# A change to a kernel

A Trainium2 kernel in Tile. Each change is traced through the code before it is run; then its result is given, and at the end why.

## The inputs

From the reference program:

~~~python
D_MODEL = 1024
BATCH = 1
SEQ = 1024
DEPTH = 2
RG_WIDTH = D_MODEL // 2
RG_BLOCKS = 8
RG_BLOCK = RG_WIDTH // RG_BLOCKS
CONV_WIDTH = 4
RG_C = 8.0
GLA_HEADS = 4
GLA_VDIM = D_MODEL // 2
GLA_KDIM = GLA_VDIM // 2
GLA_HK = GLA_KDIM // GLA_HEADS
GLA_HV = GLA_VDIM // GLA_HEADS
GLA_LOWRANK = 16
GLA_GATE_TAU = 16.0
GLA_CHUNK = 64
EVEN_IN = 2 * RG_WIDTH + 2 * GLA_KDIM + 2 * GLA_VDIM + GLA_LOWRANK
MIX_WIDTH = RG_WIDTH + GLA_VDIM
FOX_HEADS = 16
FOX_HD = D_MODEL // FOX_HEADS
FOX_BLOCK = 128
ODD_IN = 4 * D_MODEL + FOX_HEADS
D_FF = 4 * D_MODEL
N_EVEN = (DEPTH + 1) // 2
N_ODD = DEPTH // 2
ALPHA = (2 * DEPTH) ** 0.25
BETA = (8 * DEPTH) ** -0.25
LN_EPS = 1e-5
RMS_EPS = 1e-6
DEPTH_2 = 1
D_MIX = D_MODEL
D_A = D_MIX // 2
D_B = D_MIX - D_A
HEADS_A = 4
HEAD_DIM_A = D_A // HEADS_A
HEADS_B = 8
CHUNK = 128
CONV_B_WIDTH = 31
D_FF_2 = 2816
CONV_F_WIDTH = 3
D_IN = 2 * D_A + 2 * D_B
DEEPNORM_ALPHA = (2.0 * DEPTH_2) ** 0.25
_first_inputs = second_inputs
def setup_inputs(seed=0):
    out = dict(first_inputs(seed))
    for name, value in second_inputs(seed + 1).items():
        if name != "x":
            out[name + "_2"] = value
    return out
def setup_inputs(seed=0):
    import zlib
    import numpy as np
    out = dict(_drawn_inputs(seed))
    spreads = {}
    factors = {'ev_conv_b': 2.803,
     'ev_rg_ba': 44.453,
     'ev_rg_bx': 31.743,
     'ev_gla_w_up': 2.748,
     'ev_gla_b_up': 8.0,
     'ev_gla_norm_g': 6.141,
     'od_b_f': 32.28,
     'od_q_norm_g': 8.0,
     'od_k_norm_g': 8.0,
     'mlp_b1': 3.722,
     'mlp_b2': 2.675,
     'ln1_g_2': 2.69}
    for name, (base, spread) in spreads.items():
        noise = np.random.default_rng([zlib.crc32(name.encode()), seed]).standard_normal(out[name].shape)
        drawn = base * np.exp(spread * noise) if base else spread * noise
        out[name] = __import__('jax').numpy.asarray(drawn.astype(out[name].dtype))
    for name, factor in factors.items():
        out[name] = (out[name] * factor).astype(out[name].dtype)
    return out
~~~

## The kernel

This version passes the check below. Parts that the changes do not touch are left out, as marked.

~~~python
from contextlib import ExitStack
import numpy as np
import concourse.bass as bass
import concourse.tile as tile
from concourse import mybir
from concourse._compat import with_exitstack
F32 = mybir.dt.float32
F32R = mybir.dt.float32r
I32 = mybir.dt.int32
AF = mybir.ActivationFunctionType
ALU = mybir.AluOpType
AX = mybir.AxisListType
ALPHA = 4.0 ** 0.25
ALPHA2 = 2.0 ** 0.25
# ... lines 15 to 19 left out
    def add(name, n):
        for i in range(n):
            idx[name, i] = len(idx)
# ... lines 23 to 38 left out
_UNITS = _unit_index()
# ... lines 40 to 55 left out
def _layout(inp):
# ... lines 57 to 106 left out
    lng, lnb = a["ln_g"].reshape(4, 1024), a["ln_b"].reshape(4, 1024)
# ... lines 108 to 131 left out
class _Weights:
# ... lines 133 to 138 left out
    def load(self, upto, force=False):
        k = self.k
        while self.nd < min(upto, len(self.plan), self.ns + self.look):
            u = self.plan[self.nd]
            if "src" in u and not force and u["mix"] not in self.written:
                return
            if u.get("direct"):
                self.nd += 1
                continue
            t = k.t4("st")
            assert "key" in u or u["mix"] in self.written
            src = k.w_ap[_UNITS[u["key"]]] if "key" in u else u["src"]()
            k.nc.sync.dma_start(out=t, in_=src)
            self.stage[self.nd] = t
            self.nd += 1
            self.gate(self.nd - 2)
    def gate(self, i):
        u = self.plan[i] if i in self.stage else {}
        if "gate" in u and u["gate"]() is not None and i not in self.gated:
            st = self.stage[i]
            self.k.nc.gpsimd.tensor_tensor(out=st, in0=st, in1=u["gate"](), op=ALU.mult)
            self.gated.add(i)
    def split(self, upto, soft=False, lo=None):
        k, nc = self.k, self.k.nc
        while self.ns < min(upto, len(self.plan)):
            i = self.ns
            u = self.plan[i]
            if soft and ("dst" in u or "src" in u or u.get("direct") or u.get("gate", lambda: 1)() is None):
                return
            self.load(i + 1, True)
            self.load(i + 3)
            if u.get("direct"):
                self.ns += 1
                continue
            self.gate(i)
            assert "gate" not in u or i in self.gated
            st = self.stage.pop(i)
            if "dst" in u:
                d = u["dst"]()
            else:
                d = k.w8.tile([128, 2, 1024], F32R, tag="w8", name="wu")
            nc.scalar.copy(d[:, 0, :], st)
            eng = lo or nc.vector
            eng.tensor_tensor(out=d[:, 1, :], in0=st, in1=d[:, 0, :].bitcast(F32), op=ALU.subtract)
            self.done[i] = d
            self.ns += 1
            self.load(i + 4)
# ... lines 186 to 207 left out
def tile_net(ctx: ExitStack, tc: tile.TileContext, x, wts, ada, adag, cols, rows, sfm, rgw, wup, wsp, out):
# ... lines 209 to 215 left out
    t4 = ctx.enter_context(tc.tile_pool(name="t4", bufs=_T4))
    psp = ctx.enter_context(tc.tile_pool(name="psp", bufs=3, space=PS))
    pbp = ctx.enter_context(tc.tile_pool(name="pbp", bufs=2, space=PS))
    drm = ctx.enter_context(tc.tile_pool(name="drm", bufs=1, space=bass.MemoryType.DRAM))
    act, dve, pool, pe = nc.scalar, nc.vector, nc.gpsimd, _Pe(nc.tensor)
    def T4(name="t"):
        return t4.tile([128, 1024], F32, tag="t4", name=name)
    k.t4 = T4
    def W8(name="w", shape=(128, 2, 1024), dt=F32R):
        return w8.tile(list(shape), dt, tag="w8", name=name)
# ... lines 226 to 238 left out
        return psp.tile([128, 1024], F32, tag="ps", name=name)
    def PB(name="pb"):
        return pbp.tile([128, 512], F32, tag="pb", name=name)
# ... lines 242 to 255 left out
    d_h = drm.tile([14, 7, 128, 512], F32, name="d_h")
# ... lines 257 to 286 left out
        for _ in range(3):
# ... lines 288 to 294 left out
    gate_row = {}
    mixw = {}
    st = _K()
    st.direct = {}
# ... lines 299 to 302 left out
    def part(layer, units, name, p, gate, direct=()):
# ... lines 304 to 354 left out
    ws = _Weights(k, plan)
    st.written = ws.written
    bgq = []
    def bg(n=1):
        for _ in range(n):
            if bgq:
                try:
                    next(bgq[0])
                except StopIteration:
                    bgq.pop(0)
    def split(dst, src, eng_hi=None, eng_lo=None):
        (eng_hi or act.copy)(dst[:, 0, :], src)
        tt(dst[:, 1, :], src, dst[:, 0, :].bitcast(F32), SUB, eng_lo)
# ... lines 368 to 376 left out
        for _ in g:
# ... lines 378 to 386 left out
        ps = PSUM()
# ... lines 388 to 394 left out
        ps = PSUM()
        n = len(hs)
        for dh in range(2):
# ... lines 398 to 455 left out
        pb = PB()
# ... lines 457 to 462 left out
    def boundary(hs, wsx, xres, G, B, keys, evacs, spill=None, ops=None):
# ... lines 464 to 474 left out
        for t in range(8):
# ... lines 476 to 478 left out
            sums = last_sums(hs, wsx, t)
# ... lines 480 to 518 left out
        for c, _ in enumerate(fm_mms(pss[0], w[0], uT, 1)):
# ... lines 520 to 528 left out
    def load_gate(s):
        g = T4("gate")
        pool.dma_start(out=g, in_=d_gate[s:s + 1, :].to_broadcast([128, 1024]))
        gate_row[s] = g
    def xrows(alpha, gname, bname, extra, gr=None, cr=None):
# ... lines 534 to 547 left out
    def xprime(xres, alpha, gname, bname, extra):
        gr, cr = xrows(alpha, gname, bname, extra)
# ... lines 550 to 556 left out
    def tick(n=1):
        for s in list(sides):
            s[1] -= n
            while s[1] <= 0:
# ... lines 561 to 568 left out
    def drain(*gens):
        while any(not gens or s[0] in gens for s in sides):
            tick()
    def side(g):
        sides.append([g, 0])
        return g
    def fm_g(key, uT, evac, ahead=1, pre=None, mid=None, fl=3):
        w = ws.get(key, ahead=ahead)
        if pre:
            pre()
        ps = PSUM()
        for i, _ in enumerate(fm_mms(ps, w, uT, 0)):
# ... lines 581 to 585 left out
        for _ in fm_mms(ps, w, uT, 1):
            yield 1
        pend.append(lambda: evac(ps))
    def fm_last_g(keys, uT, evacs, pre=None, mid=None):
        w = [ws.get(key, ahead=1 - i) for i, key in enumerate(keys)]
        if pre:
            pre()
        ps = [PSUM() for _ in keys]
        for h in range(2):
            for i in range(2):
                for j, _ in enumerate(fm_mms(ps[i], w[i], uT, h)):
# ... lines 597 to 601 left out
                if h:
                    pend.append(lambda i=i: evacs[i](ps[i]))
    def tm_g(key, uT, evac, ahead=1, fl=9, bias=None):
        wa, wb = ws.get(key, n=2, ahead=ahead)
        for q in range(2):
# ... lines 607 to 625 left out
            pend.append(lambda ps=ps, q=q: evac(ps, 4 * q))
    def ada_sums(acc, s, g, pb=None):
        pb = pb or PB()
# ... lines 629 to 638 left out
    def ada_side(jobs, step, room=None):
        def load(s, g, q):
            t = T4("sta")
            if g < 4:
                nc.sync.dma_start(out=t, in_=ada[s, g, q])
            else:
                nc.sync.dma_start(out=t.rearrange("p (j n) -> p j n", j=2),
                                  in_=adag[s, 2 * q:2 * q + 2, :, (g - 4) * 512:(g - 3) * 512].rearrange("j p n -> p j n"))
            return t
        todo = [(s, g, q) for s, g in jobs for q in range(4)]
        nxt = load(*todo[0])
        yield step
        for i, (s, g, q) in enumerate(todo):
            t = nxt
            for j in range(2):
                ada_acc(aacc, t[:, j * 512:(j + 1) * 512], 2 * q + j)
            if i + 1 < len(todo):
                nxt = load(*todo[i + 1])
            yield step
            if q < 3:
                continue
            while room and not room():
                yield step
            if g < 4:
                ada_sums(aacc, s, g, None if room else PSUM())
            else:
                pb = PSUM()[:, 0:512]
                pe.matmul(out=pb[0:1, :], lhsT=ones[:, 0:1], rhs=aacc, start=True, stop=True)
                o = _ROFF[f"adag{s}"]
                f = slice((g - 4) * 512, (g - 3) * 512)
                gr = aacc[0:1, :]
                pool.dma_start(out=gr, in_=rows[o:o + 1, f])
                stt(gr, pb[0:1, :], 1.0, gr, ADD, ADD)
                pool.dma_start(out=d_gate[s:s + 1, f], in_=gr)
                yield step
            if g == 3:
                fold(s - 1, s, "lng", 8 * (s - 1), "lnb", 8 * (s - 1))
# ... lines 676 to 679 left out
    def start(keys, evacs, mid):
# ... lines 681 to 683 left out
        def load(g):
            f = slice(g * 256, (g + 1) * 256)
            r = []
            for i in range(2):
                t = W8("ada", (128, 2, 1024), F32)
                nc.sync.dma_start(out=t, in_=ada[0, g, 2 * i:2 * i + 2].rearrange("q p n -> p q n"))
                r.append(t)
            for i in range(4):
                nc.sync.dma_start(out=xin.t[i][:, :, f], in_=x3[:, 2 * i:2 * i + 2, f])
            return r
        stage = [load(0)]
        ws.load(1)
# ... lines 696 to 706 left out
        pss = [PSUM() for _ in range(3)]
        gens = []
        def sums(g):
            acc = T4("acc")[:, 0:512]
            for kt in range(8):
                ada_acc(acc, stage[g][kt // 4][:, kt // 2 % 2, (kt % 2) * 512:(kt % 2) * 512 + 512], kt)
            return acc
        stage.append(load(1))
        acc = sums(0)
        for g in range(4):
            ada_sums(acc, 0, g)
            if g < 3:
                w = ws.get(keys[g], ahead=0)
                gens += [[fm_mms(pss[g], w, uT, h), 0] for h in range(2)]
                ws.load(g + 2)
                if g < 2:
                    stage.append(load(g + 2))
                acc = sums(g + 1)
# ... lines 725 to 727 left out
            for kt in (2 * g, 2 * g + 1):
                for q in gens:
                    while q[1] <= kt:
# ... lines 731 to 753 left out
    def even():
        P = [_K(), _K()]
        ok = set()
        for p in P:
            p.dec = smt(16, "dec")
        def ev_q(p):
            def f(ps):
                P[p].qk = W8("qk", (128, 2, 1024), F32)
# ... lines 762 to 768 left out
        zf = T4("zf")[:, 0:128]
        pool.dma_start(out=zf, in_=sfm[0])
        zr = t4.tile([128, 8, 48], F32R, tag="t4", name="zr")
# ... lines 772 to 787 left out
        def zlow():
            ws.split(ws.ng + 1, True)
            ps = PSUM()
            yield from narrow_mms(ps, zr, uT)
# ... lines 792 to 794 left out
        def ev_v(p):
            def f(ps, t0):
                if t0 == 0:
                    P[p].v = W8("v", (128, 8, 256), F32)
# ... lines 799 to 802 left out
        def ev_g(p):
            def f(ps, t0):
                if t0 == 0:
                    P[p].g = W8("g", (128, 8, 256), F32)
# ... lines 807 to 811 left out
        def gla(p):
            X = P[p]
            a, b, ke = wk[:, 1, :], wk[:, 2, :], wk[:, 3, :]
            while ("k", p) not in ok or "zl" not in ok:
# ... lines 816 to 851 left out
            while ("v", p) not in ok:
                yield 1.55
            X.S = W8("S", (128, 16, 128), F32)
# ... lines 855 to 869 left out
            for h in range(2):
# ... lines 871 to 884 left out
                while ("g", p) not in ok:
# ... lines 886 to 909 left out
                mo = T4("mo")
# ... lines 911 to 916 left out
                st.written.add((0, 4 + 2 * p + h))
                yield 2
        R = [_K() for _ in range(4)]
        def ev_x(r):
            def f(ps):
                X = R[r]
                X.xc = xc = T4("xc") if r % 2 else wk[:, 0, :]
# ... lines 924 to 928 left out
        def rg():
# ... lines 930 to 932 left out
            for r in range(4):
                X = R[r]
                while ("x", r) not in ok:
                    yield 1.55
                yield 8
                G2 = W8("rgg", (128, 2, 1024), F32)
# ... lines 939 to 952 left out
                m = T4("rgm")
# ... lines 954 to 964 left out
        def ev_y(r):
            def f(ps):
                while r < 3 and ("h", r) not in ok:
                    tick()
                gy = T4("gy")
# ... lines 970 to 973 left out
                if r < 3:
                    pool.dma_start(out=dmix[r], in_=gy)
                    st.written.add((0, r))
                else:
                    st.direct[0, r] = W8("mixd")
                    split(st.direct[0, r], gy)
            return f
        def units():
            yield from zlow()
            yield from fm_g(("e_fm", 3), uT, ev_k(1))
            for name, n in _EVEN_ORDER:
                if name in "vg":
                    yield from tm_g(("e_tm", 2 * n + 4 * (name == "g")), uT, (ev_v if name == "v" else ev_g)(n))
                elif name == "x":
                    yield from fm_g(("e_fm", 4 + n), uT, ev_x(n))
                else:
                    yield from fm_g(("e_fm", 8 + n), uT, ev_y(n))
            load_gate(0)
            ws.look = 3
            yield from fm_last_g([("e_fm", 10), ("e_fm", 11)], uT, [ev_y(2), ev_y(3)], pre=lambda: ws.split(ws.ng + 4),
                                 mid=lambda: ws.split(ws.ng + 8))
        def glas():
            yield from gla(0)
            yield from gla(1)
        side(ada_side([(0, 4), (0, 5)] + [(1, g) for g in range(6)], 6))
# ... lines 999 to 1003 left out
    def mixer_tail(loader, alpha=1.0, free=None, last=8, lead=0):
        for i in range(8):
            ws.split(ws.ng + i + 1)
            yield 2.0
        i = ws.ng
        ws.ng += 8
        w = [blocks(j) for j in range(i, i + 8)]
        if "key" in ws.plan[i]:
            w = w[4:] + w[:4]
        xres = st.xres = Rows("xres")
# ... lines 1014 to 1022 left out
        i = st.part2 = ws.ng
        def mms(ps, t, dh, js):
            o = ps[:, dh * 512:(dh + 1) * 512]
            for j in js:
                hh, hl = w[j][:, 0, t * 128:(t + 1) * 128], w[j][:, 1, t * 128:(t + 1) * 128]
                wh, wl = w[4 + j][:, 0, dh * 512:(dh + 1) * 512], w[4 + j][:, 1, dh * 512:(dh + 1) * 512]
# ... lines 1029 to 1032 left out
        if lead:
            prev = [(PSUM(), t) for t in range(lead)]
            for j in range(4):
                for ps, t in prev:
                    for dh in range(2):
                        yield from mms(ps, t, dh, [j])
        for t in range(lead, 8):
            ps = PSUM() if not lead or t > 3 else None
            for dh in range(2):
                if ps is None:
                    ev(*prev.pop(0))
                    ps = PSUM()
                for j in range(4):
                    yield from mms(ps, t, dh, [j])
                    if prev and dh == 0 and j == 1:
                        while prev:
                            ev(*prev.pop(0))
            prev.append((ps, t))
            if free is None or free():
                ws.split(min(ws.ns + 1, i + (last if t > 3 else min(last, 4))))
        while prev:
            ev(*prev.pop(0))
    def tail_end():
        i = st.part2
        ws.split(i + 8)
        ws.ng += 8
        return [blocks(j) for j in range(i, i + 8)]
    def blocks(j):
        d = ws.plan[j].get("direct")
        return st.direct[d] if d else ws.done.pop(j)
    def diffs(uT, j, ops):
        raw = []
        for h in range(2):
            r = T4("ur")
# ... lines 1067 to 1069 left out
            raw.append(r)
        (b11, b21), (b12, b22) = [(r[:, 0:512], r[:, 512:1024]) for r in raw]
        t = [W8(f"t{i}", (128, 2, 2, 512)) for i in range(2)]
        x = T4("tx")
# ... lines 1074 to 1081 left out
        ops.append(t)
    class FmProducts:
        def __init__(self, keys, uT, ops):
            self.keys, self.n = keys, len(keys)
            self.raw, self.sum, self.ent, self.tile = {}, {}, {}, None
            self.nl = self.nx = self.ns = 0
# ... lines 1088 to 1103 left out
        def load(self, p):
            while self.nl <= min(p, self.n - 1):
                r = []
                for key in self.keys[self.nl]:
                    t = T4("sf")
                    nc.sync.dma_start(out=t, in_=wts[_UNITS[key]])
                    r.append(t)
                self.raw[self.nl] = r
                self.nl += 1
        def sums(self, p):
            while self.nx <= min(p, self.n - 1):
                q = self.nx
                self.load(q)
                ra, rb = self.raw[q]
                x = self.sum[q] = T4("wx")
                a11, a12, a21, a22 = ra[:, 0:512], ra[:, 512:1024], rb[:, 0:512], rb[:, 512:1024]
                tt(x[:, 0:512], a21, a22, ADD, pool)
                tt(x[:, 512:1024], x[:, 0:512], a11, SUB, pool)
                tt(a21, a11, a21, SUB, pool)
                self.nx += 1
        def split(self, e):
            while self.ns <= min(e, 7 * self.n - 1):
                p, i = divmod(self.ns, 7)
                self.sums(p)
                (ra, rb), x = self.raw[p], self.sum[p]
                if i == 3:
                    tt(x[:, 0:512], ra[:, 512:1024], x[:, 512:1024], SUB, pool)
                src = (ra[:, 0:512], x[:, 0:512], x[:, 512:1024], x[:, 0:512], rb[:, 0:512], ra[:, 512:1024], rb[:, 512:1024])[i]
                if self.ns % 2 == 0:
                    self.tile = W8("we", (128, 2, 2, 512))
                d = self.tile[:, :, self.ns % 2, :]
                act.copy(d[:, 0, :], src)
                tt(d[:, 1, :], src, d[:, 0, :].bitcast(F32), SUB)
                self.ent[self.ns] = d
                if i == 6:
                    del self.raw[p], self.sum[p]
                self.ns += 1
        def product(self, o, e, start):
            d, i = self.ent.pop(e), e % 7
            for kt in range(4):
                k_ = slice(kt * 128, (kt + 1) * 128)
                hi, lo = d[:, 0, k_], d[:, 1, k_]
# ... lines 1146 to 1149 left out
        def run(self, evac, step):
            ahead = _AHEAD
            self.split(ahead - 1)
            for p in range(self.n):
                a, b, c = PSUM()[:, 0:512], None, PB()
                for i in range(7):
                    if i == 5:
                        b = PB()
                    o, start = (a, c, a, c, a, b, a)[i], i in (0, 1, 5)
                    self.product(o, 7 * p + i, start)
                    evac(p, i, a, b, c)
                    if i == 0:
                        self.load(p + 1)
                    if i == 1:
                        self.sums(p + 1)
                    self.split(7 * p + i + ahead)
                    step(p, i)
    class TmProducts:
        def __init__(self, name, chunks, fresh):
# ... lines 1169 to 1175 stand in the diff
            if c >= len(self.chunks) or (c, i, f) in self.w:
                return
            ps = self.chunks[c]
            t = self.w[c, i, f] = W8("rw", (128, 4, 512), F32)
# ... lines 1180 to 1228 stand in the diff
                c, j = divmod(g, 7)
# ... lines 1230 to 1238 stand in the diff
                    o = aa[h][:, i * 512:(i + 1) * 512] if on_a else cc[0][:, i * 512:(i + 1) * 512] if h == 0 else cc[1 + i]
                    for q in range(m):
                        dh, dw, s_ = hs_[q // 2], ws_[q // 2], slice(t * 128, (t + 1) * 128)
                        hh, hl, wh, wl = dh[:, 0, q % 2, s_], dh[:, 1, q % 2, s_], dw[:, 0, q % 2, :], dw[:, 1, q % 2, :]
# ... lines 1243 to 1256 stand in the diff
                act.copy(x, s_)
            else:
                tt(x, x, s_, ADD)
    def residual_job(alpha, gname, bname, extra):
        gr, cr = xrows(alpha, gname, bname, extra)
        yield
        for t in range(8):
            z = T4("zt")
            rows_ = d_zm[t * 128:(t + 1) * 128, :]
            nc.sync.dma_start(out=z, in_=rows_)
            yield
            stt(z, z, alpha, gr, MUL, MUL)
            tt(z, z, cr, ADD, pool)
            yield
            nc.sync.dma_start(out=rows_, in_=z)
            yield
    def gated_residual(xres, gate, th, dh):
        f = slice(dh * 512, (dh + 1) * 512)
        for i in (2 * th, 2 * th + 1):
            z = T4("zi").rearrange("p (i n) -> p i n", i=2)
            nc.sync.dma_start(out=z, in_=d_zm[i * 256:(i + 1) * 256, f].rearrange("(i p) n -> p i n", p=128))
            x = xres.t[i][:, :, f]
            tt(x, x, gate_row[gate][:, f].unsqueeze(1).to_broadcast([128, 2, 512]), MUL, pool)
            tt(x, x, z, ADD)
    dq = []
    def defer(n, f):
        dq.append([n, f])
    def undefer(n=1):
        for d in dq:
            d[0] -= n
        while dq and dq[0][0] <= 0:
            dq.pop(0)[1]()
    def keep_pair(l, p, r, np_):
        if p >= np_:
            i = 2 * (p - np_)
            def out():
                nc.sync.dma_start(out=d_hx[i:i + 2].rearrange("q p n -> p q n"), in_=r)
                st.written.update({("h", l, i), ("h", l, i + 1)})
            defer(2, out)
            return
        hx = W8("hx", (128, 4, 512), F32)
# ... lines 1298 to 1302 left out
        def out():
            nc.sync.dma_start(out=d_h[p, 0], in_=a11)
            nc.sync.dma_start(out=d_h[p, 5], in_=a22)
            nc.sync.dma_start(out=d_h[p, 6], in_=a12)
            nc.sync.dma_start(out=d_h[p, 1:5].rearrange("i p n -> p i n"), in_=hx)
        defer(2, out)
    def tail_blocks():
        i = ws.ng
        ws.split(i + 8)
        ws.ng += 8
        r = [ws.done.pop(j) for j in range(i, i + 8)]
        return r[0:4], r[4:8]
    class Mlp:
# ... lines 1316 to 1319 left out
        def pair(self, p):
            if p not in self.rr:
                self.rr[p] = W8("rr", (128, 2, 1024), F32)
            return self.rr[p]
        def evac(self, f):
            def g(ps):
                r = self.pair(f // 2)[:, f % 2, :]
                act.activation(out=r, in_=ps, func=AF.Relu, bias=self.bias(f), scale=1.0)
                act.activation(out=r, in_=r, func=AF.Square)
                if f % 2:
                    keep_pair(self.l, f // 2, self.rr.pop(f // 2), 14)
            return g
        def run(self, uT, jobs=None):
# ... lines 1333 to 1339 stand in the diff
            def square(x):
                stt(x, x, 0.0, x, ALU.max, MUL)
            def evac(p, i, a, b, c):
                f = 4 + 2 * p
                b1, b2 = self.bias(f), self.bias(f + 1)
                r = self.pair(2 + p)
                c11, c12, c21, c22 = r[:, 0, 0:512], r[:, 0, 512:1024], r[:, 1, 0:512], r[:, 1, 512:1024]
                if i == 0:
                    act.activation(out=c11, in_=a, func=AF.Identity, bias=b1, scale=1.0)
                elif i == 1:
                    act.activation(out=c22, in_=c, func=AF.Identity, bias=b2, scale=1.0)
                elif i == 2:
                    act.activation(out=c12, in_=a, func=AF.Identity, bias=b1, scale=1.0)
                elif i == 3:
                    tt(c12, c12, c, ADD)
                elif i == 4:
                    tt(c22, c22, a, ADD)
                    square(c22)
                elif i == 5:
                    tt(c11, c11, b, ADD)
                    square(r[:, 0, :])
                else:
                    act.activation(out=c21, in_=a, func=AF.Relu, bias=b2, scale=1.0)
# ... lines 1363 to 1419 stand in the diff
        ca = cb = 0.0
        live = True
        def step(g):
            c0 = pe.cost
            r = next(g, 0)
            c = (pe.cost - c0) / 0.648
            tick(max(c, 0.25))
            return r, c
        def other():
            r, c = step(b)
            return r != 0, max(c, r if isinstance(r, float) else 0.1)
        while True:
# ... lines 1432 to 1437 left out
            while isinstance(r, tuple) and r[0] not in st.ok:
# ... lines 1439 to 1445 left out
            while live and cb < due:
# ... lines 1447 to 1449 left out
        while live:
            live = other()[0]
    def fox(bargs, tail):
        ok = st.ok = set()
        idr, msk = idmask[:, 0, :], idmask[:, 1, :]
        act.copy(idr, ident)
        bo = T4("bo")[:, 0:128]
# ... lines 1457 to 1460 left out
        st0 = T4("fst")
        nc.sync.dma_start(out=st0[:, 0:128], in_=sfm[1])
        zr = t4.tile([128, 8, 48], F32R, tag="t4", name="zr")
# ... lines 1464 to 1479 left out
        def ev_qk(n, i):
            def f(ps):
# ... lines 1482 to 1484 left out
                sq = T4("sq")
                act.activation(out=sq, in_=ps, func=AF.Square)
                normq.append((dst, sq, (gq, gk)[i], ("qk", n, i)))
            return f
        def ev_sig(n):
            def f(ps):
                sig[n] = wk(n % 2) if n < 7 else T4("sig")
# ... lines 1492 to 1494 left out
        def ev_v(m):
            def f(ps, t0):
                if t0 == 0:
                    vt[m] = W8("v", (128, 8, 4, 65), F32)
# ... lines 1499 to 1503 left out
        def norms():
            for _ in range(16):
                while not normq:
                    yield 2.5
                dst, sq, gcol, name = normq.pop(0)
# ... lines 1509 to 1527 left out
        def forget():
            ws.split(ws.ng + 2)
# ... lines 1530 to 1534 left out
            fr = W8("fr", (128, 2, 1024), F32)
# ... lines 1536 to 1538 left out
            def chain():
# ... lines 1540 to 1544 left out
                on = T4("fone")[0:16, :]
# ... lines 1546 to 1559 left out
        def proj():
            yield from forget()
            yield from tm_g(("o_tm", 0), uT, ev_v(0), fl=1)
            for name, n in _FOX_ORDER[1:]:
                if name == "v":
                    yield from tm_g(("o_tm", 2 * n), uT, ev_v(n), fl=1)
                elif name == "g":
                    yield from fm_g(("o_fm", 16 + n), uT, ev_sig(n), fl=1, ahead=0 if n == 7 else 1,
                                    pre=(lambda: ws.split(ws.ng + 2)) if n == 7 else None)
                else:
                    yield from fm_g(("o_fm", n), uT, ev_qk(n, 0), fl=1)
                    yield from fm_g(("o_fm", 8 + n), uT, ev_qk(n, 1), fl=1)
            flush()
            yield from tail
        class Head:
            def __init__(self, n):
                self.n, self.j, self.h = n, n // 2, n % 2
            def tiles(self):
                X, h = self, self.h
                X.A, X.B = W8("A"), W8("B")
# ... lines 1580 to 1594 left out
                else:
                    tm = T4("khi")
# ... lines 1597 to 1626 left out
            def scores(self, nxt):
# ... lines 1628 to 1638 left out
                for i in range(8):
# ... lines 1640 to 1647 left out
                    p = T4("p")
                    act.activation(out=p[:, 128 * i:1024], in_=ps[:, 128 * i:1024], func=AF.Exp)
                    yield
                    yield from nxt(i)
# ... lines 1652 to 1657 left out
                def close():
                    if X.j not in out_sb:
                        out_sb[X.j] = (wk(2) if X.j < 7 else T4("o")).rearrange("p (t c) -> p t c", c=128)
# ... lines 1661 to 1668 left out
        def finish_pair(j):
# ... lines 1670 to 1673 left out
            if j < 7:
                pool.dma_start(out=d_mix[1][j], in_=sig[j])
                st.written.add((1, j))
            else:
                st.direct[1, j] = W8("mixd")
                split(st.direct[1, j], sig[j])
        def heads():
            X = Head(0)
            for f in (("qk", 0, 0), ("qk", 0, 1), "forget"):
                while f not in ok:
                    yield (f,)
            for g, c in ((X.tiles(), 4.0), (X.rowmax(), 1.5), (X.put(), 4.0)):
                for _ in g:
# ... lines 1687 to 1689 left out
            for n in range(16):
                N = Head(n + 1) if n < 15 else None
                while ("v", X.j // 2) not in ok:
                    yield (("v", X.j // 2),)
                def nxt(i):
                    if i == 1 and fin:
                        while ("sig", fin[0]) not in ok:
                            yield (("sig", fin[0]),)
                        finish_pair(fin.pop())
                        yield
                    if N is None:
                        return
                    if i == 0:
                        for f in (("qk", N.j, 0), ("qk", N.j, 1)):
                            while f not in ok:
# ... lines 1705 to 1710 left out
                    elif i == 1:
                        for _ in N.t:
# ... lines 1713 to 1716 left out
                    else:
                        for _ in range(2 if i in (3, 5) else 1):
                            next(N.m)
                            yield
                yield from X.scores(nxt)
                if N is not None:
                    for _ in N.m:
# ... lines 1724 to 1732 left out
                if X.h:
                    fin.append(X.j)
                X = N
            while ("sig", 7) not in ok:
# ... lines 1737 to 1739 left out
        uT = boundary(*bargs, [ev_qk(0, 0), ev_qk(0, 1), ev_sig(0)], spill=(d_z[0], ALPHA, "lng1", "lnb1", None))
        side(norms())
        side(ada_side([(2, 4), (2, 5)] + [(3, g) for g in range(6)], 12))
        zip_cost(heads(), proj(), lambda: _FOX_RATE, lambda: ws.split(st.part2 + 7))
        drain()
    def second(bargs, spill):
        ok = st.ok = set()
# ... lines 1747 to 1752 left out
        def ev_g(r):
            def f(ps):
                s_ = sg[r] = T4("sg")
                act.activation(out=s_, in_=ps, func=AF.Sigmoid, bias=C("bing", r), scale=1.0)
            return f
        def ev_a(r):
            def f(ps):
                stt(wk(r).rearrange("p (two m) -> p m two", two=2), ps.rearrange("p (m two) -> p m two", two=2),
                    C("bina", r), sg.pop(r).rearrange("p (m two) -> p m two", two=2), ADD, MUL)
                ok.add(("x", r))
            return f
        def conv():
            for r in range(4):
                while ("x", r) not in ok:
                    yield 5.0
                tp = T4("cv")
                xe, xo, xs = wk(r)[:, 0:512], wk(r)[:, 512:1024], tp[:, 0:512]
                ya, yc, yb = wk(4 + r)[:, 0:512], wk(4 + r)[:, 512:1024], tp[:, 512:1024]
# ... lines 1771 to 1786 left out
        def ev_v(g):
            def f(ps, t0):
                if t0 == 0:
                    V[g] = W8("v", (128, 8, 256), F32)
                o = V[g][:, t0:t0 + 4, :]
                act.activation(out=o, in_=ps.rearrange("p (a b) -> p a b", b=256), func=AF.Gelu)
                vq.append((g, t0, o))
            return f
        def v_norms():
            for _ in range(4):
                while not vq:
                    yield 8.5
                g, t0, o = vq.pop(0)
# ... lines 1800 to 1815 left out
        def ev_u(r):
            def f(ps):
                u_ = ua[r] = T4("ua")
# ... lines 1819 to 1821 left out
        def spatial():
            for r in range(4):
                while ("v", r // 2) not in ok:
                    yield 7.5
                while ("u", r) not in ok:
# ... lines 1827 to 1833 left out
                s_ = ua.pop(r)
                s3 = T4("sv")
# ... lines 1836 to 1838 left out
                if r < 3:
                    pool.dma_start(out=d_mix[2][r], in_=s_)
                    st.written.add((2, r))
                else:
                    st.direct[2, r] = W8("mixd")
                    split(st.direct[2, r], s_)
                yield 0.05
        def channel_norm():
            for r in range(4):
                while ("cc", r) not in ok:
# ... lines 1849 to 1867 left out
            y0, t = T4("y0"), T4("y1")
# ... lines 1869 to 1878 left out
            for r in range(4):
# ... lines 1880 to 1885 left out
                if r == 3:
                    while "tail" not in ok:
                        yield 9.0
                yield 1.0
                st.direct[2, 4 + r] = W8("mixd")
                split(st.direct[2, 4 + r], o)
                yield 0.05
        def units():
            yield from fm_g(("s_fm", 5), uT, ev_a(1))
            wst = T4("wst")[:, 0:512].rearrange("p (h s) -> p h s", h=4)
# ... lines 1896 to 1898 left out
            bsp = T4("bsp")[:, 0:512].rearrange("p (h t) -> p h t", h=4)
            row_bc(bsp, "bsp", 512)
            bv = T4("bv")[0:1, 0:512]
# ... lines 1902 to 1904 left out
            yield from fm_g(("s_fm", 10), uT, ev_g(2))
# ... lines 1906 to 1915 left out
            yield from fm_g(("s_fm", 6), uT, ev_a(2))
            yield from fm_g(("s_fm", 11), uT, ev_g(3))
            yield from fm_g(("s_fm", 7), uT, ev_a(3))
            yield from tm_g(("s_tm", 0), uT, ev_v(0), bias=(on1, bvr[:, :, 0:256]))
            yield from tm_g(("s_tm", 2), uT, ev_v(1), bias=(on1, bvr[:, :, 256:512]))
            yield from fm_g(("s_fm", 0), uT, ev_u(0))
            yield from fm_g(("s_fm", 1), uT, ev_u(1))
            yield from fm_g(("s_fm", 2), uT, ev_u(2))
            yield from fm_g(("s_fm", 3), uT, ev_u(3), ahead=0, mid=lambda: ws.split(ws.ng + 4))
# ... lines 1925 to 1936 left out
        ws2 = W8("ws2", (128, 2, 4, 128), F32)
# ... lines 1938 to 1951 left out
    def ffn(bargs):
        rr, ops = {}, []
        def pair(p):
            if p not in rr:
                rr[p] = W8("rr", (128, 2, 1024), F32)
            return rr[p]
        def conv3(a, src, f):
            act.activation(out=a, in_=src, func=AF.Identity, scale=C("cfw", 3 * f + 2), bias=C("cfb", f))
            stt(a[:, 1:1024], src[:, 0:1023], C("cfw", 3 * f + 1), a[:, 1:1024], MUL, ADD)
            stt(a[:, 2:1024], src[:, 0:1022], C("cfw", 3 * f), a[:, 2:1024], MUL, ADD)
        def gate_part(f, src):
            a = pair(f // 2)[:, f % 2, :]
            conv3(a, src, f)
            act.activation(out=a, in_=a, func=AF.Silu)
        def value_part(f, src, a):
            conv3(a, src, 22 + f)
            r = pair(f // 2)
            tt(r[:, f % 2, :], r[:, f % 2, :], a, MUL)
            if f % 2:
                keep_pair(2, f // 2, rr.pop(f // 2), 9)
        def ev_g(f):
            return lambda ps: gate_part(f, ps)
        def ev_v(f):
            return lambda ps: value_part(f, ps, T4("c3"))
# ... lines 1976 to 1982 stand in the diff
        def evac(p, i, a, b, c):
            f = 2 + p
            if i == 0:
                s[0] = W8("cc", (128, 2, 1024), F32)
            cc = s[0]
            c11, c12, c21, c22 = cc[:, 0, 0:512], cc[:, 0, 512:1024], cc[:, 1, 0:512], cc[:, 1, 512:1024]
            if i == 0:
                act.copy(c11, a)
            elif i == 1:
                act.copy(c22, c)
            elif i == 2:
                act.copy(c12, a)
            elif i == 3:
                tt(c12, c12, c, ADD)
            elif i == 4:
                tt(c22, c22, a, ADD)
            elif i == 5:
                tt(c11, c11, b, ADD)
                gate_part(f, cc[:, 0, :])
# ... lines 2002 to 2015 stand in the diff
        row_bc(rr2[:, 1, :], "ln2b")
        later = []
        def scale(t, mean, y):
            for dh in range(2):
                f = slice(dh * 512, (dh + 1) * 512)
                xr = xres[:, t, f]
                if (t, dh) in _FIN_POOL:
                    nb = smt(1, "nb")
                    ts(nb, mean, y, -1.0, MUL, MUL)
                    act.activation(out=xr, in_=xr, func=AF.Identity, scale=y, bias=nb)
# ... lines 2026 to 2032 left out
        for t in range(8):
            group.append(t)
# ... lines 2035 to 2037 left out
            for dh, o in enumerate(last_sums(hs, wsx, t)):
                f = slice(dh * 512, (dh + 1) * 512)
                tt(xres[:, t, f], xres[:, t, f], o, ADD)
                dve.bn_stats(out=s6[:, dh, :], in_=xres[:, t, f])
            dve.bn_aggr(out=mv[:, len(group) - 1, :], in_=s6)
            if later and t < 7:
                scale(*later.pop(0))
            if len(group) == 2 or t > 5:
                y = rsqrt(mv[:, 0:len(group), 1], len(group), 1.0, LN_EPS, "ln")
                for i, tg in enumerate(group):
                    later.append((tg, mv[:, i, 0:1], y[:, i:i + 1]))
                group = []
            if t == 6:
                scale(*later.pop(0))
        for g in later:
            scale(*g)
    with tc.manual_schedule():
        ws.look = 2
        even()
        run(mixer_tail(lambda t: x[t * 128:(t + 1) * 128, :], ALPHA, lead=2))
        xres, w2 = st.xres, tail_end()
        def mlp_sub(l, xres, w2, side_jobs=None):
# ... lines 2060 to 2064 left out
        ws.look = 2
        hs, w2, xres = mlp_sub(0, xres, w2, [(2, g) for g in range(4)])
        ws.look = 3
        def fox_tail():
            load_gate(2)
            yield from mixer_tail(lambda t: d_z[0][t * 128:(t + 1) * 128, :], free=lambda: "wk" in st.ok, last=4)
        fox((hs, w2, xres, gb[:, 1, 0, :], gb[:, 1, 1, :], [("o_fm", 0), ("o_fm", 8), ("o_fm", 16)]),
            fox_tail())
        xres, w2 = st.xres, tail_end()
        hs, w2, xres = mlp_sub(1, xres, w2)
        second((hs, w2, xres, C("lng", 24, 8), C("lnb", 24, 8), [("s_fm", 8), ("s_fm", 4), ("s_fm", 9)]),
               (d_z[1], ALPHA2, "lng3", "lnb3", ("bout",)))
        xres, w2 = st.xres, tail_end()
        hs, w2, xres = ffn((w2[4:8], w2[0:4], xres, C("ln1g", 0, 8), C("ln1b", 0, 8), [("up", 0), ("up", 22), ("up", 1)]))
        finish(hs, w2, xres)
def kernel(**inputs):
    import concourse.bacc as _bacc
    from concourse.bass_utils import run_bass_kernel_spmd as _run
# ... lines 2083 to 2085 left out
    for name in _ORDER:
        a = np.ascontiguousarray(lay[name])
        arrays[f"in_{name}_dram"] = a
        args.append(nc.dram_tensor(f"in_{name}_dram", a.shape, mybir.dt.from_np(a.dtype), kind="ExternalInput").ap())
    args.append(nc.dram_tensor("out_0_dram", (1024, 1024), F32, kind="ExternalOutput").ap())
# ... lines 2091 to 2094 left out
~~~

## The check

Each version is built for the chip and then run in the instruction-level simulator with its race detector on. The run must end, and the outputs must be finite and agree with the reference within bounds. A version can fail by a data race, a semaphore race, a deadlock, NaN or inf, wrong values, a read of memory that it has not written, or a refusal by the build. The simulator fills memory that was never written with NaN and refuses most reads of bytes that still belong to an earlier tile. Tile gives a tile its slot at its first write; tiles of one tag take their slots in the order in which the code first writes them, while other ready work may be reordered; a deadlock over slots is found when the kernel is built.

## Change 1, to the kernel above

~~~diff
--- before.py
+++ after.py
@@ -1169,7 +1169,8 @@
             self.name, self.chunks, self.fresh = name, chunks, fresh
             self.n = 7 * len(chunks)
             self.w, self.h, self.ent = {}, {}, {}
-            self.nl = self.nx = 0
+            self.loaded, self.did = set(), set()
+            self.nx = 0
         def m(self, g):
             return len(self.chunks[g // 7])
         def weights(self, c, i, f):
@@ -1180,49 +1181,61 @@
             u = _UNITS[self.name, 2 * ps[0]]
             src = wts[u:u + 2 * len(ps)].rearrange("(q two) p n -> two p q n", two=2)[i]
             nc.sync.dma_start(out=t[:, 0:len(ps), :], in_=src[:, :, f * 512:(f + 1) * 512])
-        def load(self, g):
-            while self.nl <= min(g, self.n - 1):
-                c, j = divmod(self.nl, 7)
-                ps = self.chunks[c]
-                t = self.h[self.nl] = W8("rh", (128, 4, 512), F32)
-                nc.sync.dma_start(out=t[:, 0:len(ps), :], in_=d_h[ps[0]:ps[0] + len(ps), j].rearrange("q p n -> p q n"))
-                self.nl += 1
+        def load(self, g, k_):
+            if g >= self.n or 2 * k_ >= self.m(g) or (g, k_) in self.loaded:
+                return
+            self.loaded.add((g, k_))
+            c, j = divmod(g, 7)
+            n = min(2, self.m(g) - 2 * k_)
+            p = self.chunks[c][2 * k_]
+            t = self.h[g, k_] = T4("rh").rearrange("p (q n) -> p q n", q=2)
+            nc.sync.dma_start(out=t[:, 0:n, :], in_=d_h[p:p + n, (0, 6, 1, 2, 3, 4, 5)[j]].rearrange("q p n -> p q n"))
         def w_of(self, g):
             c, j = divmod(g, 7)
-            return self.w[(c,) + ((0, 0), (0, 0), (0, 0), (1, 1), (0, 1), (0, 0), (1, 0))[j]]
+            return self.w[(c,) + ((0, 0), (1, 0), (0, 0), (0, 0), (1, 1), (0, 1), (0, 0))[j]]
         def sums(self, g):
             while self.nx <= min(g, self.n - 1):
                 c, j = divmod(self.nx, 7)
                 m = len(self.chunks[c])
                 x, b12, b22, b21 = [self.w[(c,) + k_][:, 0:m, :] if (c,) + k_ in self.w else None
                                     for k_ in ((0, 0), (0, 1), (1, 1), (1, 0))]
-                if j == 1:
+                if j == 2:
                     tt(x, b12, x, SUB)
-                elif j == 2:
+                elif j == 3:
                     tt(x, b22, x, SUB)
+                elif j == 4:
                     tt(b12, b22, b12, SUB)
-                elif j == 5:
+                elif j == 6:
                     tt(x, b21, x, SUB)
                 self.nx += 1
         def split(self, g, k_):
-            if g >= self.n or 2 * (k_ % 2) >= self.m(g):
+            if g >= self.n or 2 * (k_ % 2) >= self.m(g) or (g, k_) in self.did:
                 return
+            self.did.add((g, k_))
             q, n = 2 * (k_ % 2), min(2, self.m(g) - 2 * (k_ % 2))
             if k_ >= 2:
                 self.sums(g)
-            src = (self.h[g] if k_ < 2 else self.w_of(g))[:, q:q + n, :]
+                src = self.w_of(g)[:, q:q + n, :]
+            else:
+                self.load(g, k_)
+                src = self.h.pop((g, k_))[:, 0:n, :]
             d = self.ent[g, k_] = W8("he", (128, 2, 2, 512))
             act.copy(d[:, 0, 0:n, :], src)
             tt(d[:, 1, 0:n, :], src, d[:, 0, 0:n, :].bitcast(F32), SUB)
         def beside(self, g, t):
+            if t == 0:
+                self.split(g + 1, 2)
+                self.split(g + 1, 3)
+            elif t < 3:
+                self.split(g + 1, t - 1)
+            else:
+                self.sums(g + 2)
+        def fetch(self, g, t):
             c, j = divmod(g, 7)
-            if t == 0:
-                self.load(g + 2)
-                if j in (3, 4):
-                    self.weights(c + 1, 0, j - 3)
-                elif j in (5, 6):
-                    self.weights(c + 1, 1, 6 - j)
-            self.split(g + 1, t)
+            if t > 1:
+                self.load(g + 2, t - 2)
+            elif t == 0 and 1 < j < 6:
+                self.weights(c + 1, *((0, 0), (1, 0), (0, 1), (1, 1))[j - 2])
         def run(self, xres, step):
             aa = None
             for g in range(self.n):
@@ -1230,9 +1243,9 @@
                 m = self.m(g)
                 if j == 0:
                     aa = [PSUM(), PSUM()]
-                if j in (1, 6):
+                if j in (1, 2):
                     cc = [PSUM(), PB(), PB()]
-                on_a, start = j in (0, 2, 4, 5), j in (0, 1, 6)
+                on_a, start = j in (0, 3, 5, 6), j in (0, 1, 2)
                 hs_, ws_ = [self.ent.pop((g, k_), None) for k_ in (0, 1)], [self.ent.pop((g, k_), None) for k_ in (2, 3)]
                 for t in range(4):
                     h, i = divmod(t, 2)
@@ -1243,14 +1256,15 @@
                         pe.matmul(out=o, lhsT=hh, rhs=wh, start=start and q == 0, stop=False, skip_group_check=not start)
                         pe.matmul(out=o, lhsT=hh, rhs=wl, start=False, stop=False, skip_group_check=not start)
                         pe.matmul(out=o, lhsT=hl, rhs=wh, start=False, stop=q == m - 1, skip_group_check=not start)
+                    self.beside(g, t)
                     if not on_a and h == 1:
                         self.add(xres, c, j, t, 1, o)
                     elif i == 1:
                         self.add(xres, c, j, 2 * h, 2, aa[h] if on_a else cc[0])
-                    self.beside(g, t)
+                    self.fetch(g, t)
                     step(g, t)
         def add(self, xres, c, j, t, n, o):
-            th, dh, fresh = ((0, 0, 1), (1, 1, 1), (0, 1, 1), (0, 1, 0), (1, 1, 0), (1, 0, 1), (0, 0, 0))[j]
+            th, dh, fresh = ((0, 0, 1), (0, 0, 0), (1, 1, 1), (0, 1, 1), (0, 1, 0), (1, 1, 0), (1, 0, 1))[j]
             x = xres.t[(4 * th + t) // 2][:, t % 2:t % 2 + n, dh * 512:(dh + 1) * 512]
             s_ = o.rearrange("p (i n) -> p i n", n=512)
             if fresh and c == 0 and self.fresh:
@@ -1333,7 +1347,7 @@
             l = self.l
             fm_unit((f"w1_{l}", 3), uT, self.evac(3), ahead=0)
             fp = FmProducts([((f"w1_{l}", f), (f"w1_{l}", f + 1)) for f in range(4, 32, 2)], uT, self.ops)
-            tp = TmProducts(f"w2_{l}", [[0, 1], [2, 3, 4, 5], [6, 7, 8, 9], [10, 11, 12, 13]], True)
+            tp = TmProducts(f"w2_{l}", [[0, 1, 2, 3], [4, 5, 6], [7, 8, 9], [10, 11, 12, 13]], True)
             fp.split(2)
             flush()
             s = {}
@@ -1363,57 +1377,60 @@
                     act.activation(out=c21, in_=c21, func=AF.Square)
                     self.rr.pop(2 + p)
                     defer(1, lambda: keep_pair(l, 2 + p, r, 14))
+            load_gate(2 * l + 1)
+            bgq.append(residual_job(ALPHA, f"lng{2 * l}", f"lnb{2 * l}", (f"b2_{l}", 2 * l + 1)))
             def step(p, i):
                 undefer()
-                if p == fp.n - 1:
+                if p < fp.n - 1:
+                    if i % 2:
+                        bg()
+                else:
                     begin(tp, i)
             fp.run(evac, step)
             undefer(9)
             undefer(9)
-            return second_half(l, tp, 2 * l + 1, residual_job(ALPHA, f"lng{2 * l}", f"lnb{2 * l}", (f"b2_{l}", 2 * l + 1)), jobs)
+            return second_half(l, tp, 2 * l + 1, jobs)
     def begin(tp, i):
         if i == 0:
             tp.weights(0, 0, 0)
+            tp.load(0, 0)
+            tp.load(0, 1)
         elif i == 1:
-            tp.load(0)
+            tp.weights(0, 1, 0)
+            tp.split(0, 2)
+            tp.split(0, 3)
+        elif i == 2:
             tp.weights(0, 0, 1)
-        elif i == 2:
-            for k_ in range(4):
-                tp.split(0, k_)
-            tp.load(1)
+            tp.split(0, 0)
+            tp.load(1, 0)
         elif i == 3:
+            tp.split(0, 1)
+            tp.load(1, 1)
             tp.weights(0, 1, 1)
-            tp.sums(1)
         elif i == 4:
-            tp.weights(0, 1, 0)
-    def second_half(l, tp, gate, job, jobs=None):
+            tp.sums(2)
+    def second_half(l, tp, gate, jobs=None):
         xres = Rows("acc")
         if gate is None:
-            for _ in job:
-                pass
             for i in range(4):
                 nc.sync.dma_start(out=xres.t[i], in_=d_zm[i * 256:(i + 1) * 256, :].rearrange("(i p) n -> p i n", p=128))
         else:
-            def work():
-                load_gate(gate)
-                yield from job
-                if jobs:
-                    yield from ada_side(jobs, 1, lambda: st.j in (0, 4, 5))
-            bgq.append(work())
+            load_gate(gate)
+            if jobs:
+                bgq.append(ada_side(jobs, 1, lambda: st.j in (0, 4, 5, 6)))
         def step(g, t):
             c, j = divmod(g, 7)
             st.j = j
-            if jobs or t % 2 == 0:
+            if jobs:
                 bg()
             if g >= tp.n - 7:
-                if gate is not None and t == 3 and j in (3, 4, 5):
-                    gated_residual(xres, gate, *((0, 1), (1, 1), (1, 0))[j - 3])
-                if j > 2:
-                    ws.split(min(ws.ng + 8, max(ws.ns, ws.ng + 2 * (j - 3) + (t + 1) // 2)))
+                if gate is not None and t == 3 and j in (2, 5, 6):
+                    gated_residual(xres, gate, *((0, 0), (0, 1), (1, 1))[(2, 5, 6).index(j)])
+                ws.split(min(ws.ng + 8, max(ws.ns, ws.ng + (4 * j + t) // 3)))
         tp.run(xres, step)
         bg(99)
         if gate is not None:
-            gated_residual(xres, gate, 0, 0)
+            gated_residual(xres, gate, 1, 0)
         hs, w2 = tail_blocks()
         return hs, w2, xres
     def zip_cost(a, b, rate, at_end):
@@ -1976,7 +1993,7 @@
         uT = boundary(*bargs, [ev_g(0), ev_v(0), ev_g(1)], ops=ops)
         fm_unit(("up", 23), uT, ev_v(1), ahead=0)
         fp = FmProducts([(("up", f), ("up", 22 + f)) for f in range(2, 22)], uT, ops)
-        tp = TmProducts("dn", [[0, 1], [2, 3, 4], [5, 6, 7, 8]], False)
+        tp = TmProducts("dn", [[0, 1, 2], [3, 4, 5], [6, 7, 8]], False)
         fp.split(2)
         flush()
         s = {}
@@ -2002,14 +2019,18 @@
             else:
                 act.copy(c21, a)
                 defer(1, lambda: value_part(f, cc[:, 1, :], cc[:, 0, :]))
+        bgq.append(residual_job(ALPHA2, "ln1g", "ln1b", None))
         def step(p, i):
             undefer()
-            if p == fp.n - 1:
+            if p < fp.n - 1:
+                if i % 2:
+                    bg()
+            else:
                 begin(tp, i)
         fp.run(evac, step)
         undefer(9)
         undefer(9)
-        return second_half(2, tp, None, residual_job(ALPHA2, "ln1g", "ln1b", None))
+        return second_half(2, tp, None)
     def finish(hs, wsx, xres):
         rr2 = W8("orow", (128, 2, 1024), F32)
         row_bc(rr2[:, 0, :], "ln2g")
~~~

### Trace

1. Hunks in order.
- `TmProducts.__init__`: `nl` goes, sets `loaded` and `did` come.
- `load(g, k_)`: operand loads from `d_h` become half tiles of tag `t4` instead of whole `W8("rh")`; slot order `(0, 6, 1, 2, 3, 4, 5)[j]`.
- `w_of`, `sums`, `split`: the product with b21 moves from place 6 to place 1.
- `beside`/`fetch`: splits, sums and loads are re-timed.
- `run`: `cc` is taken at j in (1, 2), `on_a` is (0, 3, 5, 6), `start` is (0, 1, 2); `beside` moves before `add`.
- `add`: the target table is permuted.
- `Mlp.run`: chunks `[0,1,2,3],[4,5,6],...`; `load_gate` is called before `fp.run`, and the residual job starts during it.
- `begin`, `second_half`: new prologue; `room` is now `st.j in (0, 4, 5, 6)`; gated residuals and weight splits are re-timed.
- `ffn`: chunks of three and an early residual job.

2. Is the product permutation consistent? The new order of old products is 0, 6, 1, 2, 3, 4, 5. `w_of` gives (0,0),(1,0),(0,0),(0,0),(1,1),(0,1),(0,0), which is the old list permuted. `add` gives (0,0,1),(0,0,0),(1,1,1),(0,1,1),(0,1,0),(1,1,0),(1,0,1), also the old list permuted. `keep_pair` writes slots 0, 5, 6 and 1:5, and slot 6 (a12) meets b21 at target (0,0). These values match.

3. Does an in-place weight sum overtake a reader? At j=0, t=3 (for chunk 0 already in `begin` at i=4), `sums(2)` sets x = b12 - x; raw x for product 0 was already split. At j=1, t=0, x is split for product 2; at t=3 `sums(3)` changes x. At j=2, t=0, x is split for product 3; at t=3 `sums(4)` changes b12. At j=3, t=0, b22 is split; at j=4, t=0, changed b12 is split; at t=3 `sums(6)` changes x using raw b21. At j=5, t=0, x is split for product 6. Every change follows the last reader of the earlier value.

4. Are the weights present? `begin` loads (0,0) at i=0, (1,0) at i=1, (0,1) at i=2 and (1,1) at i=3, while `sums(2)` at i=4 needs only x and b12. For a later chunk, `fetch` at t=0 of j=2..5 loads all four, and the first split is at j=6, t=0. This closes.

5. Is each `d_h` pair written before its load? Chunk 0 now has pairs 0..3, which `keep_pair` receives early in `fp.run`; the first loads come at p=13. The last pairs belong to later chunks, and both `undefer(9)` calls precede `second_half`. Closed, since `undefer()` in `step` issues the stores of these pairs during `fp.run`.

6. Is the residual job finished before `d_zm` is read? A full job takes 1 + 8*3 yields and a final call to end, 26 calls of `next`. `Mlp` gives 13 values of p times 3 odd i, 39 calls; `ffn` gives 19*3 = 57. The job has ended before `second_half`, so `bgq` is empty there if nothing older stood in it.

7. PSUM tag `ps` has three slots. At j=0 `aa` takes two. At j=1 `cc[0]` takes the third, read by `add` at j=1, t=1. At j=2 a new `cc[0]` reuses it and lives until `add` at j=4, t=1. Products 2 and 4 share `cc` because j=3 is on `aa`. This fits in three slots.

8. Tag `pb`: `pbp` has `bufs=2`. At j=1 both tiles of `cc[1:3]` are written at t=2 and t=3 and evacuated by `add` at those t. At j=2 a new pair is allocated. The line `else cc[1 + i]` makes t=2 and t=3 write them, and j=4 accumulates in them again because `start` is (0, 1, 2) and `cc` is only renewed at (1, 2). Their last readers are therefore the `add` calls at j=4, t=2 and t=3. Both `pb` slots are held from j=2, t=3 until then.

9. Who else asks for `pb`? `ada_sums(aacc, s, g, None if room else PSUM())` with `room` set passes None, and `pb = pb or PB()` takes a `pb` tile. The guard was `(0, 4, 5)`, right when the shared `cc` ran over j=1..3 and j=6 used it again. It is now `(0, 4, 5, 6)`. Under the new order j=6 is free, but j=4 is the last place that uses `cc`. Can a job reach `ada_sums` at j=4 before t=2?

10. Run the job for `mlp_sub(0, ..., [(2, g) for g in range(4)])`. `bg()` is called once per (g, t), after `st.j = j`. Call 1 loads and yields; calls 2, 3, 4 and 5 accumulate q=0..3 and yield. Call 6 reaches `while room and not room()`. Call 6 is index 5, so g=1, t=1 and j=1: not room. It waits through j=1, 2 and 3. Call 17 is index 16, g=4, t=0, where `st.j` is 4 and `room()` is true. `ada_sums` takes its `PB()` there.

11. State at that point: `cc[1]` and `cc[2]`, written at j=2, t=2 and t=3, hold both slots. The new tile's first write must wait for one to be released. The release of `cc[1]` needs `add` at j=4, t=2, which reads after the TensorE matmuls of j=4, t=2. Those matmuls stand after `ada_sums` in program order. The body of `ada_sums` is left out, but its sibling branch shows the pattern: a `pe.matmul` into the tile reducing `aacc` with `ones`. Such a matmul would sit in front of the j=4, t=2 matmuls on the in-order matmul stream (the Trainium skill's TensorE page: matmuls start and complete in program order), waiting for a slot that only they can lead to freeing.

12. Could the build slip the later matmuls ahead? The code runs under `with tc.manual_schedule():`, whose name points to written order being kept; its behaviour is not printed. If ready work could move, the cycle could dissolve, so some doubt stays. The old guard kept out every j where `cc` was live, which agrees with written order being binding.

13. Remaining places. `load_gate` called twice gives two `gate` tiles; the second replaces the first in `gate_row` with the same data, apart from slots. `t4` now carries up to four `rh` halves plus `gate` and `sta` tiles; `_T4` is left out, so no total can be formed. The `w8` load falls by the `rh` tiles. Gated residuals: (0,0) at j=2 follows its last product at j=1; (0,1) at j=5 follows j=4, (1,1) at j=6 follows j=5 and (1,0) comes at the end after j=6. All are after their final `add`.

14. Weighing: products, sums, stores and residual timing hold. The guard at j=4 lets a third `pb` tile be asked for while both slots wait on later matmuls. With fixed counts it is met at g=4, t=0 of the first MLP, on every schedule that keeps the written order. The forecast is a slot deadlock found when the kernel is built, with the unseen `_T4` count only adding risk of the same kind.

Verdict before the run: it deadlocks (chance of passing: 13 in 100).

### Result

The version deadlocked.

~~~text
DeadlockException: Deadlock detected!
Tile pb_6161 (needed by I-6162, InstMatmult from kernel.py::203) is waiting for a slot of tag 'pb' (without tag= or offset=, a tile's tag is its name) of pool 'pbp' (bufs=2); all of that tag's slots are held by pb_6001, pb_6002.
Tile sta_6212 (needed by I-6213, InstDMACopy from kernel.py::643) is waiting for a slot of tag 't4' of pool 't4' (bufs=7); all of that tag's slots are held by gate_5841, rh_6124, rh_6139, rh_6208, sta_5948, sta_6170, sta_6190.
If the tiles on a line above must be live at the same time, raise bufs= for their tag or give some of them another tag.
  line 2112, in kernel: with tile.TileContext(nc) as tc:
~~~

## Trying a fix

Steps 9 to 11 found it: `pb_6161` is the `ada_sums` tile let in at j=4, and `pb_6001`, `pb_6002` are `cc[1:3]`. The line for `sta_6212` likely follows, its held `sta` tiles awaiting accumulation behind that matmul. The guard must admit only j in (0, 5, 6).

~~~diff
--- before.py
+++ after.py
@@ -1418,5 +1418,5 @@
             load_gate(gate)
             if jobs:
-                bgq.append(ada_side(jobs, 1, lambda: st.j in (0, 4, 5, 6)))
+                bgq.append(ada_side(jobs, 1, lambda: st.j in (0, 5, 6)))
         def step(g, t):
             c, j = divmod(g, 7)
~~~

At j=0, 5 and 6 no product holds a `pb` tile, so `ada_sums` finds a slot. Its four sums fall at g=5, 6, 7 and 12, well before the last chunk. One `sta` tile waits longer, beside a `gate` and about three `rh` halves, within the seven `t4` slots. The remaining risk is the last chunk, where earlier weight splits add `st` and `wu` tiles to tags whose full use is not printed. Chance of passing: 77 in 100.

The patched version passed the check.

The run confirms the guard: the `t4` line went with it and `_T4` was untouched. It does not show the forecast's slot counts, and the version was not run on a chip. The patch cures the fault and gives up only j=4 as a place for a sum. The cause's "must admit only j in (0, 5, 6)" is too narrow: j=1 leaves room too, since `add` reads each `cc` tile at the t that writes it, though this rests on the left-out body of `ada_sums` freeing its own tile, and no run tried it.

## Why change 1 failed

A background job may take a slot of a shared tag only where a slot is free, or where one of the tiles that hold the slots can be released without work that stands behind the job's own. The slot rule is in the message, and the lifetimes are in the code. Before the change the guard was `(0, 4, 5)`, and the shared `cc` was finished at j=3. Permuting the products moved its last use to j=4, but the list kept that index.

On a chip. The build stops while the instructions are being ordered, so no program exists and nothing reaches a chip.

The trace in hindsight. The forecast was right, and steps 8 to 11 found the cause; step 10's count to g=4, t=0 decided it. Step 5's "early in `fp.run`" holds only for pairs 2 and 3: pairs 0 and 1 come from `self.evac`, outside the products of `fp.run`, and the conclusion stands. Step 13's "up to four `rh` halves" is a loose bound: with `fetch` at t=2 and t=3 and `split` at t=1 and t=2, at most two are loaded and not yet split in written order; the message shows three held in the stuck state. Steps 11 and 12 rested on the left-out body of `ada_sums` and on a guess about `tc.manual_schedule()`. The result bears both out: the waiting tile is needed by an InstMatmult, and no reordering dissolved the cycle. It also gives `_T4` as 7, and the patched version passes with that count, so the `t4` line was a consequence and not a second shortage.

To carry over. When the order of accumulating products is permuted, recompute for every index the span over which each shared PSUM tile stays live, and check any index list that lets a background job take a slot of the same tag against that span.
